# A change to a kernel

A Trainium2 kernel in raw Bass. Each change is traced through the code before it is run; then its result is given, and at the end why.

## The inputs

From the reference program:

~~~python
D_MODEL = 1024
BATCH = 1
SEQ = 512
DEPTH = 1
HEAD_DIM = 64
GRID_W = 64
NA_HEADS = 8
NA_WIN_ROWS = 8
NA_WIN_COLS = 16
NA_QCOL_BLOCK = 16
NA_KCOL_BLOCK = NA_QCOL_BLOCK + NA_WIN_COLS
DIL_CONFIGS = ((128, 1), (512, 4), (2048, 16))
DIL_HEADS_PER_GROUP = 4
DIL_N_GROUPS = len(DIL_CONFIGS)
DIL_QBLOCK = 64
ROT_DIM = HEAD_DIM // 4
ROPE_THETA = 500000.0
NA_WIDTH = NA_HEADS * HEAD_DIM
DIL_WIDTH = DIL_N_GROUPS * DIL_HEADS_PER_GROUP * HEAD_DIM
DIL_OUT_WIDTH = DIL_HEADS_PER_GROUP * HEAD_DIM
IN_WIDTH = 3 * NA_WIDTH + 3 * DIL_WIDTH + 2 * D_MODEL
PEER_HEADS = 8
PEER_NKEYS = 128
PEER_NEXPERTS = PEER_NKEYS * PEER_NKEYS
PEER_QDIM = 256
PEER_TOPK = 16
PEER_CHUNK = 256
PLE_DIM = 256
RMS_EPS = 1e-6
DEPTH_2 = 2
CHUNK = 64
N_EVEN = (DEPTH_2 + 1) // 2
N_ODD = DEPTH_2 // 2
DIFF_HEADS = 4
DIFF_HEAD_DIM = 64
DIFF_V_DIM = 2 * DIFF_HEAD_DIM
DIFF_WIDTH = DIFF_HEADS * DIFF_V_DIM
Q_BLOCK = 128
POOL_WINDOWS = (2, 4, 8, 16)
POOL_GROUPS = len(POOL_WINDOWS)
def setup_inputs(seed=0):
    out = dict(first_inputs(seed))
    for name, value in second_inputs(seed + 1).items():
        if name != "x":
            out[name + "_2"] = value
    return out
def setup_inputs(seed=0):
    import zlib
    import numpy as np
    out = dict(_drawn_inputs(seed))
    spreads = {}
    factors = {'qk_norm_dil': 2.931,
     'norm_ple': 3.419,
     'norm_final_2': 8.08,
     'ab_lambda_2': 3.387,
     'ab_subln_2': 5.201,
     'gla_b_gk_2': 3.288,
     'gla_norm_2': 27.522,
     'norm_ffn_2': 3.887}
    for name, (base, spread) in spreads.items():
        noise = np.random.default_rng([zlib.crc32(name.encode()), seed]).standard_normal(out[name].shape)
        drawn = base * np.exp(spread * noise) if base else spread * noise
        out[name] = jnp.asarray(drawn.astype(out[name].dtype))
    for name, factor in factors.items():
        out[name] = (out[name] * factor).astype(out[name].dtype)
    return out
~~~

## The kernel

This version passes the check below. Parts that the changes do not touch are left out, as marked.

~~~python
from contextlib import ExitStack
import concourse.bass as bass
from concourse import mybir
import numpy as np
F32 = mybir.dt.float32
F32R = mybir.dt.float32r
U32 = mybir.dt.uint32
I32 = mybir.dt.int32
ACT = mybir.ActivationFunctionType
ALU = mybir.AluOpType
AX = mybir.AxisListType
P = 128
T = 512
D = 1024
DC = D // P
# ... lines 16 to 18 left out
RING = 4
# ... lines 20 to 29 left out
GB = 64
# ... lines 31 to 46 left out
T_AB = T_PLE + 10
T_ABO = T_AB + 16
T_F0 = T_ABO + 8
T_GLA = T_F0 + 64
T_GLO = T_GLA + 24
T_F1 = T_GLO + 8
T_END = T_F1 + 64
U_TOP = 32
U_GATE = 64
U_REST = U_TOP + U_GATE
W_PLE = T_U
W_AB = W_PLE + 10
W_F0 = W_AB + 24
W_GLA = W_F0 + 32
W_F1 = W_GLA + 32
H_MIX = 8
# ... lines 63 to 68 stand in the diff
X_AB = X_PLE + DC
X_F0 = X_AB + 4 * DC
X_GLA = X_F0 + DC
X_F1 = X_GLA + 4 * DC
QK_BANK = [0, 1, 6, 7]
MS_BANK = [7, 7, 3, 7, 3, 3, 7, 3]
C_GAIN = 0
# ... lines 76 to 80 left out
C_EPS = 85
C_LAM = 96
C_END = 352
M_ID, M_D, M_256, M_128, M_64, M_ROT = range(6)
# ... lines 85 to 95 left out
def window():
    see = np.zeros((P, 3, GR, NB_WIN), bool)
    for kind, j in ((0, 0), (1, 1), (2, 3)):
# ... lines 99 to 150 left out
def program(nc, a, out, gates):
    with ExitStack() as ctx:
        sems = {}
        def S(name):
            if name not in sems:
                sems[name] = ctx.enter_context(nc.semaphore(name))
            return sems[name]
# ... lines 158 to 163 left out
        xT = sb("xT", [P, DC, T])
        hS = sb("hS", [P, 2, DC, T], F32R)
        ring_at = nc.sbuf_base
        ring = sb("ring", [P, RING, DC, P])
        rhigh = sb("rhigh", [P, RING, DC, P], F32R)
        mats = sb("mats", [P, 6, P])
        small = sb("small", [P, C_END])
        sq = sb("sq", [P, 2, T])
        std = sb("std", [P, 2, T])
        rstd = sb("rstd", [P, 2, T])
        ARENA = 28100
        arena_at = nc.sbuf_base
        arena = sb("arena", [P, ARENA])
        pb = ctx.enter_context(nc.psum_tensor("pb", [P, 8, 512], F32))
        rlow = over(ring_at, 0, [P, RING, DC, P], F32R)
        def mat(n):
            return mats[:, n, :]
        def col(c):
            return small[:, c:c + 1]
        class Area:
            def __init__(self, at=0):
                self.at = at
            def take(self, *dims, dt=F32):
                size = int(np.prod(dims))
                if dt is F32R:
                    v = over(arena_at, self.at, [P, *dims], dt)
                    self.at += size
                    return v[tuple(slice(None) for _ in range(len(dims) + 1))]
                v = arena[:, self.at:self.at + size]
                self.at += size
                assert self.at <= ARENA, self.at
                if dt is not F32:
                    v = v.bitcast(dt)
                if len(dims) == 1:
                    return v
                names = "abcd"[:len(dims)]
                left = " ".join(names)
                return v.rearrange(f"p ({left}) -> p {left}", **dict(zip(names[1:], dims[1:])))
# ... lines 202 to 219 left out
        A.at = at_work
# ... lines 221 to 223 left out
        mS = Area(0).take(2, DC, T, dt=F32R)
        B = Area(2 * DC * T)
        sig = B.take(2, 2, T)
        mt = B.take(2, 2, T)
        acts = nc.dram_tensor("acts", (NK, P, T), F32, kind="Internal").ap()
        actS = Area().take(2, 2, 8, T, dt=F32R)
        ga = Area(2 * 2 * 8 * T).take(2, T)
        C = Area()
        gbuf = C.take(2, P, GB)
        C2 = Area()
# ... lines 234 to 248 left out
        score = C.take(TT, PH, TOPK)
        gsum = C.take(TT * PH)
        at_ch = C.at
        chT = C.take(3, T)
        oh1 = C.take(8, P)
        oh2 = C.take(2, 8, P)
        ua = C.take(4, T)
# ... lines 256 to 261 stand in the diff
        et = E.take(2, T)
        F = Area()
        dq = F.take(4, T)
        dk = F.take(4, T)
        dv = F.take(4, T)
        du = F.take(4, T)
        dot = F.take(4, T)
        poolc = F.take(4, T)
        poolw = F.take(4, P)
        diffm = F.take(T)
        dsc = F.take(2, 2, T)
        dpt = F.take(2, T)
        st2 = F.take(2, 8)
# ... lines 275 to 280 stand in the diff
        lv = G.take(TT, D)
        at_sg = G.at
        lg = G.take(DC, T)
        lb = G.take(GH, T)
        latt = G.take(TT, GH, P)
        at_lev = G.at
        lqs = G.take(2, GH * T)
# ... lines 288 to 290 left out
        at_gw = G.at
        gkw = G.take(8, 16)
        gkwh = G.take(8, 16, dt=F32R)
        gkwl = Area(at_gw).take(8, 16, dt=F32R)
# ... lines 295 to 297 left out
        lz = Area(at_lev).take(4, T)
        la = Area(at_lev + 4 * T).take(4, T)
        loT = Area(at_lev + 8 * T).take(DC, T)
        lot = Area(at_lev + 4 * T).take(2, T)
        lkt = Area(at_gw).take(TT, GH, P)
        state = [b[:, :, :].rearrange("p a (b v) -> p (a b) v", v=256) for b in (sq, std)]
        block = ctx.enter_context(nc.Block())
        @block.sync
        def _(sp):
            sp.dma_start(xT[:, :, :], a["xT"]).then_inc(S("x_in"), 16)
            sp.dma_start(mats[:, :, :], a["c_mats"]).then_inc(S("consts"), 16)
            sp.dma_start(small[:, :], a["small"]).then_inc(S("consts"), 16)
            def tile(n, src):
                if n >= RING:
                    sp.wait_ge(S("tile_done"), n - RING + 1)
                sp.dma_start(ring[:, n % RING, :, :], src).then_inc(S(f"w{n % RING}"), 16)
# ... lines 314 to 333 left out
            sp.wait_ge(S("x_upd"), X_MIX)
# ... lines 335 to 344 left out
            def act_out(k):
                sp.wait_ge(S("e_read"), k + 1)
# ... lines 347 to 349 left out
            for k in range(NK):
# ... lines 351 to 363 left out
                if 114 <= k < 118:
                    j = k - 110
                    sp.wait_ge(S("e_raw"), j - 3)
                    act_in(j, j)
            def out_tile(g, j, r):
                n = T_V + 16 * j + r
                sp.wait_ge(S("tile_done"), g * 16 + (n - RING + 1))
                src = a["ev"][bass.ds(g * 16 + (16 * j + r // 8 * 8), 8), :, r % 8, :]
                sp.dma_start(ring[:, n % RING, :, :], src.rearrange("k p o -> p k o"))\
                    .then_inc(S(f"w{n % RING}"), 16)
# ... lines 374 to 378 left out
            for r in range(4):
                sp.wait_ge(S("e_raw"), r + 5)
                act_in(r, 8 + r)
            with sp.Fori(0, 7) as g:
                for r in range(16):
                    out_tile(g, 0, r + 4)
                    sp.wait_ge(S("e_raw"), g * 16 + (r + 9))
                    act_in(r, g * 16 + (r + 12))
            for r in range(12):
# ... lines 388 to 390 left out
                if r < 4:
                    sp.wait_ge(S("e_raw"), 121 + r)
                    act_in(r, 124 + r)
            tiles(T_PLE, T_PLE + RING, W_PLE)
            sp.wait_ge(S("x_upd"), X_PEER)
# ... lines 396 to 398 left out
            sp.wait_ge(S("x_upd"), X_PLE)
# ... lines 400 to 403 left out
            def ffn(layer, t0):
                src0 = (W_F0, W_F1)[layer]
                for i, (kind, j) in enumerate(ffn_tiles()):
                    tile(t0 + i, a["w"][src0 + j] if kind == "u" else down(layer, j // 8, j % 8))
            ffn(0, T_F0)
            tiles(T_GLA, T_GLA + 8, W_GLA)
            sp.wait_ge(S("x_upd"), X_F0)
# ... lines 411 to 416 left out
            for c in range(DC):
                sp.wait_ge(S("final_done"), c + 1)
                sp.dma_start(out[:, c, :], xT[:, c, :]).then_inc(S("stored"), 16)
            sp.wait_ge(S("stored"), 16 * DC)
        @block.gpsimd
        def _(gp):
            def split(s, n, g=0, step=0):
                gp.wait_ge(S("w_high"), g * step + rounded(n))
                gp.tensor_tensor(rlow[:, s, :, :], ring[:, s, :, :], rhigh[:, s, :, :].bitcast(F32),
                                 ALU.subtract).then_inc(S("w_split"), 1)
# ... lines 427 to 435 left out
            def keep(n):
                gp.wait_ge(S(f"w{n % RING}"), 16 * (n // RING + 1))
# ... lines 438 to 452 left out
            for gi in range(4):
# ... lines 454 to 462 left out
                gp.tensor_tensor(src, src, poolc[:, gi, :], ALU.mult).then_inc(S("pool_b"), 1)
                gp.wait_ge(S("pool_b"), gi + 1)
                gp.tensor_tensor(du[:, gi, :], src, du[:, gi, :], ALU.subtract).then_inc(S("pooled"), 1)
# ... lines 466 to 469 left out
        def _(pe):
            mm = pe.matmul
            def three(dst, a_high, a_low, b_high, b_low, start, stop):
                mm(dst, a_high, b_high, start=start, stop=False)
                mm(dst, a_high, b_low, start=False, stop=False)
                return mm(dst, a_low, b_high, start=False, stop=stop)
# ... lines 476 to 478 left out
            def norm(k):
                if k == 3:
                    pe.wait_ge(S("x_upd"), X_PLE)
                for c in range(DC):
                    pe.wait_ge(S("sq_done"), 8 * k + c + 1)
                    mm(pb[:, MS_BANK[k], :], mat(M_D), sq[:, c % 2, :], start=c == 0, stop=c == DC - 1)\
                        .then_inc(S("sq_used"), 1)
            def linear(n, bank, h=hS, hwait=None, chunks=range(DC)):
                w = slot(n)
                for i, c in enumerate(chunks):
                    if hwait is not None:
                        pe.wait_ge(S("h_done"), hwait + i + 1)
                    m = three(pb[:, bank, :], rhigh[:, w, c, :], rlow[:, w, c, :], h[:, 0, c, :], h[:, 1, c, :],
                              i == 0, i == DC - 1)
                m.then_inc(S("tile_done"), 1)
# ... lines 494 to 506 left out
            for i in range(22):
                if i < 20:
                    if i >= 3:
                        pe.wait_ge(S("qk_normed"), max(i - 3, 1))
                    linear(T_QKNA + i, QK_BANK[i % 4], hwait=0 if i == 0 else None)
# ... lines 512 to 526 left out
            for k, (tile0, tokens) in enumerate(pairs):
# ... lines 528 to 535 left out
                pe.sem_inc(S("tile_done"), 2)
# ... lines 537 to 609 left out
            for o in range(DC):
                b0 = (o % 2) * 4
                if o >= 2:
                    pe.wait_ge(S("h_raw"), H_MIX + o - 1)
                linear(T_GATE + 3 * o, b0)
                linear(T_GATE + 3 * o + 1, b0 + 1)
                w = slot(T_GATE + 3 * o + 2)
                for c in range(4):
                    mm(pb[:, b0 + 2, :], ring[:, w, c, :], naT[:, c, :], start=c == 0, stop=c == 3)
                for c in range(2):
                    m = mm(pb[:, b0 + 3, :], ring[:, w, 4 + c, :], dilT[:, c, :], start=c == 0, stop=c == 1)
                m.then_inc(S("tile_done"), 1)
            pe.wait_ge(S("h_raw"), H_MIX + 7)
            for o in range(DC):
                if o >= 4:
                    pe.wait_ge(S("x_upd"), o - 3)
                linear(T_OUT + o, o % 4, h=mS, hwait=H_MIX if o == 0 else None)
            norm(1)
            for i in range(PH + 1):
                if i < PH:
                    for half in range(2):
                        if i >= 2:
                            pe.wait_ge(S("q_copied"), 2 * (i - 2) + half + 1)
                        linear(T_QUERY + 2 * i + half, (0, 6)[i % 2] + half,
                               hwait=H_NORM[1] if i == 0 and half == 0 else None)
                if i >= 1:
                    s = i - 1
                    if s == 0:
                        pe.wait_ge(S("keys_in"), 32)
                    pe.wait_ge(S("q_copied"), 2 * s + 2)
                    if s >= 2:
                        pe.wait_ge(S("s_copied"), s - 1)
                    for half in range(2):
                        for t in range(TT):
                            m = mm(pb[:, 2 + 2 * (s % 2) + half, t * P:(t + 1) * P],
# ... lines 645 to 657 stand in the diff
                pe.wait_ge(S("w_split"), g * step + (n + 1))
                if c == 0:
                    pe.wait_ge(S("e_act"), g * step + (e + 8))
                pe.wait_ge(S("x_upd"), g * step + (x - 3))
                for k in range(8):
                    m = three(pb[:, 4 + c % 4, :], rhigh[:, n % RING, k, :], rlow[:, n % RING, k, :],
                              actS[:, half, 0, k, :], actS[:, half, 1, k, :], k == 0, k == 7)
                m.then_inc(S("tile_done"), 1)
            pe.wait_ge(S("s_copied"), 7)
            for k in range(U_TOP - 2):
                up(T_U + k, k)
            pe.wait_ge(S("gate_done"), 1)
            for n in range(3):
                for t in range(TT):
                    src = (choice[:, n, t, :] if n < 2 else
                           score[:, t, :, :].rearrange("p h k -> p (h k)"))
                    m = pe.transpose(pb[:, 4 + n, t * P:(t + 1) * P], src, mat(M_ID))
                m.then_inc(S("ch_turned"), 1)
            for k in range(U_TOP - 2, U_TOP):
                up(T_U + k, k)
            pe.wait_ge(S("ch_copied"), 3)
            for t in range(T):
# ... lines 680 to 684 left out
                mm(pb[:, 4 + (t // 4) % 4, (t % 4) * P:(t % 4 + 1) * P], oh2[:, t // 8 % 2, t % 8, :],
                   oh1[:, t % 8, :], start=True, stop=True).then_inc(S("oh_used"), 1)
                if t % 8 == 7:
                    up(T_U + U_TOP + t // 8, U_TOP + t // 8)
            for k in range(U_REST, NK):
                up(T_U + k, k)
# ... lines 691 to 696 left out
            for half in range(2):
                w = slot(T_PLE + 5 * half)
                if half:
                    pe.wait_ge(S("x_upd"), X_PEER + 4)
                for o in range(4):
                    if half == 0 and o == 3:
                        pe.wait_ge(S("std_done"), 3)
                    for c in range(2):
                        m = mm(pb[:, o, :], ring[:, w, o * 2 + c, :], pT[:, c, :], start=c == 0, stop=c == 1)
                m.then_inc(S("tile_done"), 1)
                for o in range(4):
                    if half == 1:
                        pe.wait_ge(S("e_sig"), o + 1)
                    linear(T_PLE + 5 * half + 1 + o, 4 + o, hwait=H_NORM[2] if half == 0 and o == 0 else None)
            norm(3)
            for i in range(8):
                if i >= 4:
                    pe.wait_ge(S("d_copied"), i - 3)
                linear(T_AB + i, i % 4, hwait=H_NORM[3] if i == 0 else None)
            for n in range(2 * TT):
# ... lines 717 to 720 left out
                if n % TT == TT - 1:
                    pe.wait_ge(S("dv_done"), n + 1)
                    pe.sem_inc(S("tile_done"), 2)
            for i in range(4):
                pe.wait_ge(S("d_copied"), 4 + i + 1)
                linear(T_AB + 12 + i, i)
            pe.wait_ge(S("d_copied"), 20)
            def diff_scores(s):
                i, h = divmod(s, 4)
                for e in range(2):
                    m = mm(pb[:, (s % 2) * 2 + e, 0:(i + 1) * P], dq[e * HD:(e + 1) * HD, h, i * P:(i + 1) * P],
                           dk[e * HD:(e + 1) * HD, h, 0:(i + 1) * P], start=True, stop=True)
                return m
            def diff_turn(s):
# ... lines 735 to 737 left out
                for b in range(i + 1):
                    m = pe.transpose(pb[:, 4 + s % 2, b * P:(b + 1) * P], dsc[:, s % 2, 0, b * P:(b + 1) * P],
                                     mat(M_ID))
                return m
            def diff_out(s):
                i, h = divmod(s, 4)
                for b in range(i + 1):
                    m = mm(pb[:, 6 + s % 2, 0:P], dv[:, b, h * P:(h + 1) * P], dpt[:, s % 2, b * P:(b + 1) * P],
                           start=b == 0, stop=b == i)
                return m
            attention(16, DIFF0, diff_scores, diff_turn, diff_out)
            for h in range(4):
                if h >= 2:
                    pe.wait_ge(S("do_std"), h - 1)
                    pe.wait_ge(S("h_raw"), H_CAT + 2 * h - 2)
                pe.wait_ge(S("do_sq"), h + 1)
                mm(pb[:, h % 2, :], mat(M_128), sq[:, h % 2, :], start=True, stop=True).then_inc(S("do_ms"), 1)
                pe.wait_ge(S("pooled"), h + 1)
                mm(pb[:, 2 + h % 2, :], poolw[:, h, :], du[:, h, :], start=True, stop=True)\
                    .then_inc(S("pool_mm"), 1)
            for o in range(DC):
                if o >= 4:
                    pe.wait_ge(S("x_upd"), X_PLE + o - 3)
                linear(T_ABO + o, 4 + o % 4, hwait=H_CAT if o == 0 else None,
                       chunks=[cat_chunk(n) for n in range(DC)])
            def ffn(k, layer, t0, x0):
# ... lines 764 to 771 stand in the diff
            norm(5)
            for i in range(8):
                if i >= 4:
                    pe.wait_ge(S("l_copied"), i - 3)
                linear(T_GLA + i, i % 4, hwait=H_NORM[5] if i == 0 else None)
            pe.wait_ge(S("gkw_split"), 1)
            for c in range(DC):
                m = three(pb[0:16, 4, :], gkwh[:, c, :], gkwl[:, c, :], hS[:, 0, c, :], hS[:, 1, c, :],
                          c == 0, c == DC - 1)
            m.then_inc(S("gk_low"), 1)
            for n in range(4 * TT):
# ... lines 783 to 786 left out
                if n % TT == TT - 1:
                    pe.wait_ge(S("lv_done"), n + 1)
                    pe.sem_inc(S("tile_done"), 2)
            pe.wait_ge(S("gkl_copied"), 1)
            pe.wait_ge(S("l_copied"), 8)
            for h in range(GH):
                m = mm(pb[:, h, :], gku[0:16, h * P:(h + 1) * P], gkl[0:16, :], start=True, stop=True)
            m.then_inc(S("gk_done"), 1)
            for i in range(8):
# ... lines 796 to 799 left out
                linear(T_GLA + 16 + i, 6 + i % 2)
# ... lines 801 to 806 left out
            for n in range(7):
# ... lines 808 to 816 left out
                for t in range(TT):
                    for h in range(GH):
                        at = slice(h * T + t * P, h * T + (t + 1) * P)
# ... lines 820 to 827 left out
            for c in range(NCH):
                t, p0 = c // 2, (c % 2) * CH
                if c < NCH - 1:
                    if c >= 2:
                        pe.wait_ge(S("state_done"), c)
                    for h in range(GH):
                        m = mm(pb[:, 2 + 2 * (c % 2) + h // 2, (h % 2) * 256:(h % 2 + 1) * 256],
# ... lines 835 to 840 left out
                for h in range(GH):
                    for v in range(2):
                        dst = pb[:, c % 2, (h * 2 + v) * CH:(h * 2 + v + 1) * CH]
                        mm(dst, lv[:, t, h * 256 + v * P:h * 256 + (v + 1) * P], latt[:, t, h, p0:p0 + CH],
                           start=True, stop=False)
                        m = mm(dst, state[c % 2][:, h, v * P:(v + 1) * P],
                               lqs[:, 0, h * T + c * CH:h * T + (c + 1) * CH], start=False, stop=True)
                m.then_inc(S("lo_done"), 1)
            for h in range(GH):
                for v in range(2):
                    pe.wait_ge(S("lo_sq"), 2 * h + v + 1)
                    m = mm(pb[:, 6 + h % 2, :], mat(M_256), sq[:, v, :], start=v == 0, stop=v == 1)
                    m.then_inc(S("lo_sqmm"), 1)
                if 1 <= h < 3:
                    pe.wait_ge(S("lo_std"), h)
            for o in range(DC):
                if o >= 4:
                    pe.wait_ge(S("x_upd"), X_F0 + o - 3)
                linear(T_GLO + o, o % 4, hwait=H_LO if o == 0 else None)
            ffn(6, 1, T_F1, X_GLA)
            norm(7)
        @block.scalar
# ... lines 863 to 869 stand in the diff
                for m in range(made[0], n + 1):
                    if m not in WHOLE:
                        part(m % RING, 16 * (m // RING + 1))
                made[0] = max(made[0], n + 1)
            def part(s, count):
                sc.wait_ge(S(f"w{s}"), count)
                sc.activation(rhigh[:, s, :, :], ring[:, s, :, :], ACT.Copy).then_inc(S("w_high"), 1)
            def norm(k, x_before):
                for c in range(DC):
                    g = 8 * k + c
                    if k == 0:
                        if c == 0:
                            sc.wait_ge(S("x_in"), 16)
                            sc.wait_ge(S("consts"), 32)
                    else:
                        sc.wait_ge(S("x_upd"), x_before - 7 + c)
                    if g >= 2:
                        sc.wait_ge(S("sq_used"), g - 1)
                    sc.activation(sq[:, c % 2, :], xT[:, c, :], ACT.Square).then_inc(S("sq_done"), 1)
                sc.wait_ge(S("sq_used"), 8 * k + 8)
                sc.activation(std[:, 0, :], pb[:, MS_BANK[k], :], ACT.Sqrt, bias=eps).then_inc(S("std_done"), 1)
                if k < 7:
                    parts([0, T_QUERY, T_PLE, T_AB, T_F0, T_GLA, T_F1][k] + 2)
                    for c in range(DC):
                        high(H_NORM[k] + c, hS[:, 0, c, :], sq[:, c % 2, :])
            norm(0, 0)
            for i in range(21):
                if i < 20:
                    parts(T_QKNA + i + 3)
                    sc.wait_ge(S("tile_done"), T_QKNA + i + 1)
                    if i >= 2:
                        sc.wait_ge(S("qk_ms"), i - 1)
                    sc.activation(sq[:, i % 2, :], pb[:, QK_BANK[i % 4], :], ACT.Square).then_inc(S("qk_sq"), 1)
                if i >= 1:
                    j = i - 1
                    sc.wait_ge(S("qk_ms"), j + 1)
                    if j == 0:
                        sc.wait_ge(S("rstd_done"), 1)
# ... lines 908 to 910 left out
                    sc.activation(std[:, j % 2, :], pb[:, 2 + j % 2, :], ACT.Sqrt,
                                  bias=col(C_EPS + 1) if query else eps,
                                  scale=64.0 if query else 1.0).then_inc(S("qk_std"), 1)
            for n in range(5 * TT):
# ... lines 915 to 920 left out
                sc.activation(dst, pb[:, 6 + n % 2, 0:2 * P], ACT.Copy).then_inc(S("v_copied"), 1)
# ... lines 922 to 947 left out
            for o in range(DC + 1):
                if o < DC:
                    for e in range(2):
                        parts(T_GATE + 3 * o + e + 3)
                        sc.wait_ge(S("tile_done"), T_GATE + 3 * o + e + 1)
# ... lines 953 to 961 left out
            for i in range(PH + 1):
                if i < PH:
                    for half in range(2):
                        parts(T_QUERY + 2 * i + half + 3)
                        sc.wait_ge(S("tile_done"), T_QUERY + 2 * i + half + 1)
# ... lines 967 to 979 left out
            def gelu(k):
                parts(T_U + k + 3)
                sc.wait_ge(S("tile_done"), T_U + k + 1)
                if k >= 4:
                    sc.wait_ge(S(f"a_out{k % 4}"), 16 * (k // 4))
                sc.activation(ua[:, k % 4, :], pb[:, k % 4, :], ACT.Gelu).then_inc(S("e_read"), 1)
            def act_high(e, half, k, g=0, step=0):
                sc.wait_ge(S("e_raw"), g * step + (e + 1))
                sc.activation(actS[:, half, 0, k, :], std[:, k % 2, :], ACT.Copy).then_inc(S("e_high"), 1)
# ... lines 989 to 995 left out
            for n in range(3):
                sc.wait_ge(S("ch_turned"), n + 1)
                sc.activation(chT[:, n, :], pb[:, 4 + n, :], ACT.Copy).then_inc(S("ch_copied"), 1)
            for k in range(U_TOP - 2, U_TOP):
                gelu(k)
            for q in range(T // 4):
# ... lines 1002 to 1005 left out
                t0 = 4 * q % GB
                src = pb[:, 4 + q % 4, :].rearrange("p (t i) -> p i t", i=P)
                sc.activation(gbuf[:, b % 2, :, t0:t0 + 4], src, ACT.Copy).then_inc(S("gb_copied"), 1)
# ... lines 1009 to 1016 left out
            with sc.Fori(0, 7) as g:
                for r in range(16):
                    m = T_V + r + 3
                    part(m % RING, g * 64 + 16 * (m // RING + 1))
                    if r % 8 == 0:
                        sc.wait_ge(S("tile_done"), g * 16 + (T_V + r))
                    act_high(8 + r, (r // 8 + 1) % 2, r % 8, g, 16)
            made[0] = T_V + 115
            for r in range(112, NK):
                parts(T_V + r + 3)
                if r < 120:
# ... lines 1028 to 1043 stand in the diff
                        act_high(e, j // 8 % 2, k)
            norm(2, X_PEER)
            for o in range(DC):
                parts(T_PLE + 4 + o + (o >= 4))
                sc.wait_ge(S("tile_done"), T_PLE + 2 + o + (o >= 4))
                if o >= 2:
                    sc.wait_ge(S("x_upd"), X_PEER + o - 1)
                sc.activation(esig[:, o % 2, :], pb[:, 4 + o % 4, :], ACT.Sigmoid).then_inc(S("e_sig"), 1)
            norm(3, X_PLE)
            for i in range(8):
                parts(T_AB + i + 3)
                sc.wait_ge(S("tile_done"), T_AB + i + 1)
                dst = dq[:, i, :] if i < 4 else dk[:, i - 4, :]
                sc.activation(dst, pb[:, i % 4, :], ACT.Copy, scale=0.125 if i < 4 else 1.0)\
                    .then_inc(S("d_copied"), 1)
            for n in range(2 * TT):
                if n % TT == 0:
                    parts(T_AB + 8 + 2 * (n // TT) + 3)
                sc.wait_ge(S("dv_done"), n + 1)
                h = n // TT * 2 * P
                sc.activation(dv[:, n % TT, h:h + 2 * P], pb[:, 4 + n % 4, 0:2 * P], ACT.Copy)\
                    .then_inc(S("d_copied"), 1)
            for i in range(4):
                parts(T_AB + 12 + i + 3)
                sc.wait_ge(S("tile_done"), T_AB + 12 + i + 1)
                sc.activation(du[:, i, :], pb[:, i, :], ACT.Copy).then_inc(S("d_copied"), 1)
            sc.wait_ge(S("lam_dot"), 1)
            sc.activation(lam[:, 2:4], lam[:, 0:2], ACT.Exp).then_inc(S("lam_exp"), 1)
            parts(T_ABO + 3)
            def diff_exp(s):
                w = (s // 4 + 1) * P
                for e in range(2):
                    v = dsc[:, s % 2, e, 0:w]
                    m = sc.activation(v, v, ACT.Exp, bias=st2[:, s % 2, 2 + e:3 + e],
                                      accum_out=st2[:, s % 2, 4 + e:5 + e])
                return m
            attention(16, DIFF0, diff_exp,
                      lambda s: sc.activation(dpt[:, s % 2, 0:(s // 4 + 1) * P],
                                              pb[:, 4 + s % 2, 0:(s // 4 + 1) * P], ACT.Copy))
            sc.wait_ge(S("at_out"), DIFF0 + 16)
            for h in range(4):
                if h >= 2:
                    sc.wait_ge(S("do_ms"), h - 1)
                sc.activation(sq[:, h % 2, :], dot[:, h, :], ACT.Square).then_inc(S("do_sq"), 1)
                sc.wait_ge(S("do_ms"), h + 1)
                if h >= 2:
                    sc.wait_ge(S("do_rstd"), h - 1)
                sc.activation(std[:, h % 2, :], pb[:, h % 2, :], ACT.Sqrt, bias=col(C_EPS + 2),
# ... lines 1092 to 1101 stand in the diff
                parts(T_GLA + i + 3)
                sc.wait_ge(S("tile_done"), T_GLA + i + 1)
                dst2 = lq[:, i, :] if i < 4 else lk[:, i - 4, :]
                sc.activation(dst2, pb[:, i % 4, :], ACT.Copy, scale=float(P ** -0.5) if i < 4 else 1.0)\
                    .then_inc(S("l_copied"), 1)
            sc.wait_ge(S("gk_low"), 1)
            sc.activation(gkl[0:16, :], pb[0:16, 4, :], ACT.Copy).then_inc(S("gkl_copied"), 1)
            for n in range(4 * TT):
                if n % TT == 0:
                    parts(T_GLA + 8 + 2 * (n // TT) + 3)
                sc.wait_ge(S("lv_done"), n + 1)
                h = n // TT * 2 * P
                sc.activation(lv[:, n % TT, h:h + 2 * P], pb[:, 6 + n % 2, 0:2 * P], ACT.Copy)\
                    .then_inc(S("lv_copied"), 1)
            sc.wait_ge(S("la_a"), 1)
            for h in range(GH):
                sc.activation(lz[:, h, :], pb[:, h, :], ACT.Abs, bias=col(C_BGK + h)).then_inc(S("lz_a"), 1)
            sc.wait_ge(S("lz_a"), 4)
            lzf = lz.rearrange("p h t -> p (h t)")
            sc.activation(lzf, lzf, ACT.Exp, scale=-1.0).then_inc(S("lz_b"), 1)
            sc.wait_ge(S("lz_b"), 1)
            sc.activation(lzf, lzf, ACT.Ln, bias=col(C_EPS + 3)).then_inc(S("lz_c"), 1)
            for i in range(8):
                parts(T_GLA + 16 + i + 3)
                sc.wait_ge(S("tile_done"), T_GLA + 16 + i + 1)
                sc.activation(lg[:, i, :], pb[:, 6 + i % 2, :], ACT.Silu).then_inc(S("lg_copied"), 1)
            parts(T_GLO + 3)
# ... lines 1129 to 1133 left out
            sc.activation(lkt.rearrange("p t h k -> p (t h k)"),
                          pb[:, 0:4, :].rearrange("p b n -> p (b n)"), ACT.Copy).then_inc(S("lkt_copied"), 1)
# ... lines 1136 to 1145 left out
            for c in range(NCH):
                sc.wait_ge(S("lo_done"), c + 1)
                sc.activation(loT[:, :, c * CH:(c + 1) * CH],
                              pb[:, c % 2, :].rearrange("p (v i) -> p v i", i=CH), ACT.Copy)\
                    .then_inc(S("lo_copied"), 1)
            sc.wait_ge(S("lo_copied"), NCH)
            for h in range(GH):
                for v in range(2):
                    if 2 * h + v >= 2:
                        sc.wait_ge(S("lo_sqmm"), 2 * h + v - 1)
                    sc.activation(sq[:, v, :], loT[:, 2 * h + v, :], ACT.Square).then_inc(S("lo_sq"), 1)
                sc.wait_ge(S("lo_sqmm"), 2 * h + 2)
                if h >= 2:
                    sc.wait_ge(S("lo_rstd"), h - 1)
# ... lines 1160 to 1166 stand in the diff
        def _(ve):
            def norm(k):
                ve.wait_ge(S("std_done"), k + 1)
                ve.reciprocal(rstd[:, 0, :], std[:, 0, :]).then_inc(S("rstd_done"), 1)
                ve.wait_ge(S("rstd_done"), k + 1)
                if k == 7:
                    for c in range(DC):
                        ve.scalar_tensor_tensor(xT[:, c, :], xT[:, c, :], col(C_GAIN + 8 * k + c), rstd[:, 0, :],
                                                ALU.mult, ALU.mult).then_inc(S("final_done"), 1)
                    return
                split(H_NORM[k],
                      lambda c, to: ve.scalar_tensor_tensor(to, xT[:, c, :], col(C_GAIN + 8 * k + c),
                                                            rstd[:, 0, :], ALU.mult, ALU.mult),
                      sq, lambda c: c, hS)
            def split(h0, write, tmp, chunk, dst):
                for c in range(DC + 1):
                    if c < DC:
                        if c >= 2:
                            ve.wait_ge(S("h_done"), h0 + c - 1)
                        write(c, tmp[:, c % 2, :]).then_inc(S("h_raw"), 1)
                    if c >= 1:
                        ve.wait_ge(S("h_high"), h0 + c)
                        ve.tensor_tensor(dst[:, 1, chunk(c - 1), :], tmp[:, (c - 1) % 2, :],
                                         dst[:, 0, chunk(c - 1), :].bitcast(F32), ALU.subtract).then_inc(S("h_done"), 1)
            norm(0)
            ve.wait_ge(S("rope_in"), 16)
            for i in range(22):
                if i < 20:
                    ve.wait_ge(S("qk_std"), i + 1)
                    if i == 0:
                        ve.wait_ge(S("h_done"), 8)
                    ve.reciprocal(rstd[:, i % 2, :], std[:, i % 2, :]).then_inc(S("qk_rstd"), 1)
# ... lines 1199 to 1261 left out
            def na_prob(s):
                ve.reciprocal(st1[:, s % 2, 6:8], st1[:, s % 2, 4:6]).then_inc(S("at_rsum"), 1)
# ... lines 1264 to 1283 left out
            def dil_prob(s):
                ve.reciprocal(st1[:, s % 2, 6:7], st1[:, s % 2, 4:5]).then_inc(S("at_rsum"), 1)
# ... lines 1286 to 1294 left out
            def merge(o, to):
                b0 = (o % 2) * 4
                ve.wait_ge(S("tile_done"), T_GATE + 3 * o + 3)
# ... lines 1298 to 1303 left out
            def add_x(c, bank):
                return ve.tensor_tensor(xT[:, c, :], pb[:, bank, :], xT[:, c, :], ALU.add)\
                    .then_inc(S("x_upd"), 1)
            for o in range(DC):
                ve.wait_ge(S("tile_done"), T_OUT + o + 1)
                add_x(o, o % 4)
            ve.wait_ge(S("x_upd"), X_MIX)
# ... lines 1311 to 1381 left out
            ve.tensor_tensor(cand.rearrange("p t n -> p (t n)")[:, 0:512]
# ... lines 1383 to 1385 left out
                             ALU.subtract).then_inc(S("gate_sub"), 1)
# ... lines 1387 to 1393 left out
            ve.reciprocal(gsum, gsum).then_inc(S("gate_sum"), 1)
# ... lines 1395 to 1399 left out
            for t in range(T):
# ... lines 1401 to 1406 left out
                ve.tensor_scalar(oh1[:, t % 8, :], iota, chT[:, 0, t:t + 1], chT[:, 2, t:t + 1],
                                 ALU.is_equal, ALU.mult).then_inc(S("oh_done"), 1)
            def act_low(e, half, k, g=0, step=0):
                ve.wait_ge(S("e_high"), g * step + (e + 1))
                ve.tensor_tensor(actS[:, half, 1, k, :], std[:, k % 2, :], actS[:, half, 0, k, :].bitcast(F32),
                                 ALU.subtract).then_inc(S("e_act"), 1)
            def gated(e, g=0):
                ve.wait_ge(S(f"a_in{e % 4}"), g * 64 + 16 * (e // 4 + 1))
                ve.wait_ge(S(f"g{e % 4}"), g * 64 + 16 * (e // 4 + 1))
                if e >= 2:
                    ve.wait_ge(S("e_act"), g * 16 + (e - 1))
                ve.tensor_tensor(std[:, e % 2, :], va_in[:, e % 4, :], gtile[:, e % 4, :], ALU.mult)\
                    .then_inc(S("e_raw"), 1)
            def add_down(n, x, g=0, step=0):
                ve.wait_ge(S("tile_done"), g * step + (n + 1))
                ve.wait_ge(S("x_upd"), g * step + (x - 7))
# ... lines 1423 to 1438 left out
            ve.wait_ge(S("x_upd"), X_PEER)
            norm(2)
            for o in range(DC):
# ... lines 1442 to 1445 left out
                ve.tensor_tensor(xT[:, o, :], xT[:, o, :], et[:, o % 2, :], ALU.add).then_inc(S("x_upd"), 1)
            ve.wait_ge(S("x_upd"), X_PLE)
# ... lines 1448 to 1454 left out
            ve.tensor_tensor(lam[:, 4:5], lam[:, 3:4], lam[:, 2:3], ALU.subtract).then_inc(S("lam_a"), 1)
# ... lines 1456 to 1464 left out
            def diff_prob(s):
                w = (s // 4 + 1) * P
                ve.reciprocal(st2[:, s % 2, 6:8], st2[:, s % 2, 4:6]).then_inc(S("at_rsum"), 1)
                ve.wait_ge(S("at_rsum"), DIFF0 + s + 1)
                v1, v2 = dsc[:, s % 2, 0, 0:w], dsc[:, s % 2, 1, 0:w]
                ve.tensor_scalar(v1, v1, st2[:, s % 2, 6:7], None, ALU.mult)
                ve.tensor_scalar(v2, v2, st2[:, s % 2, 7:8], lam[:, 5:6], ALU.mult, ALU.mult)\
# ... lines 1472 to 1478 left out
            def cat(n, to):
                h = n // 2
                if n % 2 == 0:
                    ve.wait_ge(S("do_std"), h + 1)
                    ve.reciprocal(rstd[:, h % 2, :], std[:, h % 2, :]).then_inc(S("do_rstd"), 1)
                    ve.wait_ge(S("do_rstd"), h + 1)
                    if h == 0:
                        ve.wait_ge(S("at_out"), DIFF0 + 16)
                    return ve.scalar_tensor_tensor(to, dot[:, h, :], col(C_SUBLN), rstd[:, h % 2, :],
                                                   ALU.mult, ALU.mult)
                ve.wait_ge(S("pool_mm"), h + 1)
# ... lines 1490 to 1515 stand in the diff
            ve.tensor_copy(gkwh, gkw).then_inc(S("gkw_high"), 1)
            ve.wait_ge(S("gkw_high"), 1)
            ve.tensor_tensor(gkwl, gkw, gkwh.bitcast(F32), ALU.subtract).then_inc(S("gkw_split"), 1)
            ve.memset(latt, 0.0)
            ve.wait_ge(S("gk_done"), 1)
            for h in range(GH):
                m = ve.tensor_scalar(la[:, h, :], pb[:, h, :], col(C_BGK + h), 0.0, ALU.add, ALU.min)
# ... lines 1523 to 1526 left out
            ve.tensor_tensor(laf, laf, lz.rearrange("p h t -> p (h t)"), ALU.subtract).then_inc(S("la_b"), 1)
            ve.wait_ge(S("la_b"), 1)
            ve.tensor_scalar(laf, laf, 1.0 / 16, None, ALU.mult).then_inc(S("la_c"), 1)
            ve.wait_ge(S("la_c"), 1)
            for h in range(GH):
                m = ve.tensor_tensor_scan(lb[:, h, :], scan, la[:, h, :], 0.0, ALU.mult, ALU.add)
# ... lines 1533 to 1538 left out
            ve.tensor_tensor(lks[:, 0, :].rearrange("p (n w) -> p n w", w=CH),
                             lbc[:, :, CH - 1:CH].to_broadcast([P, GH * NCH, CH]), lbc, ALU.subtract)\
# ... lines 1541 to 1545 left out
            ve.tensor_tensor(lks[:, 0, :], lks[:, 0, :], lkf, ALU.mult).then_inc(S("lkd_done"), 1)
# ... lines 1547 to 1557 left out
            for n in range(6):
# ... lines 1559 to 1570 left out
                ve.tensor_tensor(qb[:, :, 1, :], b[:, :, 1, :], ref, ALU.subtract).then_inc(S("lev_sub"), 1)
                ve.tensor_tensor(kb[:, :, 0, :], ref, b[:, :, 0, :], ALU.subtract).then_inc(S("lev_sub"), 1)
                ve.wait_ge(S("lev_exp"), 2 * n + 1)
                ve.tensor_tensor(qb[:, :, 1, :], qb[:, :, 1, :], halves(lqf)[:, :, 1, :], ALU.mult)
                ve.wait_ge(S("lev_exp"), 2 * n + 2)
                ve.tensor_tensor(kb[:, :, 0, :], kb[:, :, 0, :], halves(lkf)[:, :, 0, :], ALU.mult)\
# ... lines 1577 to 1582 left out
            ve.tensor_tensor(lqs[:, 0, :], lqs[:, 0, :], lqf, ALU.mult).then_inc(S("lqe_done"), 1)
            ve.memset(state[0], 0.0).then_inc(S("state_done"), 1)
            ve.wait_ge(S("ebl_done"), 1)
            for c in range(NCH - 1):
# ... lines 1587 to 1590 left out
                for h in range(GH):
                    m = ve.scalar_tensor_tensor(state[(c + 1) % 2][:, h, :], state[c % 2][:, h, :], ebl[:, h * NCH + c:h * NCH + c + 1],
                                                pb[:, 2 + 2 * (c % 2) + h // 2, (h % 2) * 256:(h % 2 + 1) * 256],
                                                ALU.mult, ALU.add)
                m.then_inc(S("state_done"), 1)
            def gated_heads(n, to):
                h = n // 2
                if n % 2 == 0:
                    ve.wait_ge(S("lo_std"), h + 1)
                    ve.reciprocal(rstd[:, h % 2, :], std[:, h % 2, :]).then_inc(S("lo_rstd"), 1)
                    ve.wait_ge(S("lo_rstd"), h + 1)
                ve.scalar_tensor_tensor(loT[:, n, :], loT[:, n, :], col(C_GLAN + n), rstd[:, h % 2, :],
                                        ALU.mult, ALU.mult).then_inc(S("lo_normed"), 1)
# ... lines 1604 to 1613 stand in the diff
           norm_ffn, peer_w_query, peer_sub_keys, peer_expert_u, peer_expert_v, norm_ple, w_ple_gate, w_ple,
           norm_mix_2, norm_ffn_2, norm_final_2, ab_w_in_2, ab_lambda_2, ab_subln_2, pool_w_2, pool_scale_2,
           ab_w_out_2, gla_w_in_2, gla_w_gk_up_2, gla_b_gk_2, gla_norm_2, gla_w_out_2, ffn_w1_2, ffn_w2_2):
    import concourse.bacc as bacc
    from concourse.bass_utils import run_bass_kernel_spmd
    def tiles(w, k=DC):
        w = np.asarray(w)
# ... lines 1621 to 1638 left out
    for k, v in enumerate(norms):
        small[:, C_GAIN + 8 * k:C_GAIN + 8 * k + 8] = columns(v)
# ... lines 1641 to 1652 left out
    at = np.arange(P)
# ... lines 1654 to 1683 left out
~~~

## The check

Each version is built for the chip and then run in the instruction-level simulator with its race detector on. The run must end, and the outputs must be finite and agree with the reference within bounds. A version can fail by a data race, a semaphore race, a deadlock, NaN or inf, wrong values, a read of memory that it has not written, or a refusal by the build. The simulator fills memory that was never written with NaN and refuses most reads of bytes that still belong to an earlier tile.

## Change 1, to the kernel above

~~~diff
--- before.py
+++ after.py
@@ -63,6 +63,7 @@
 H_CAT = 40
 H_LO = 64
 H_NORM = [0, 16, 24, 32, 48, 56, 72, 80]
+H_PLAIN = H_NORM[4]
 X_MIX = 8
 X_PEER = X_MIX + 16 * DC
 X_PLE = X_PEER + DC
@@ -256,6 +257,7 @@
         C.at = at_ch
         va_in = C.take(4, T)
         gtile = C.take(4, T)
+        hF = Area(ARENA - 2 * DC * T).take(2, DC, T, dt=F32R)
         E = Area()
         pT = E.take(2, T)
         esig = E.take(2, T)
@@ -275,6 +277,7 @@
         ptmp = F.take(2, T)
         lam = F.take(8)
         lamp = F.take(2, HD)
+        assert F.at <= ARENA - 2 * DC * T
         G = Area()
         lq = G.take(GH, T)
         lk = G.take(GH, T)
@@ -645,13 +648,13 @@
                                    qh[:, s % 2, half, t * P:(t + 1) * P], keys[:, half, :],
                                    start=True, stop=True)
                     m.then_inc(S("s_done"), 1)
-            def up(n, e, g=0, step=0):
+            def up(n, e, g=0, step=0, h=hS):
                 pe.wait_ge(S("w_split"), g * step + (n + 1))
                 if e >= 4:
                     pe.wait_ge(S("e_read"), g * step + (e - 3))
                 for c in range(DC):
-                    m = three(pb[:, e % 4, :], rhigh[:, n % RING, c, :], rlow[:, n % RING, c, :], hS[:, 0, c, :],
-                              hS[:, 1, c, :], c == 0, c == DC - 1)
+                    m = three(pb[:, e % 4, :], rhigh[:, n % RING, c, :], rlow[:, n % RING, c, :], h[:, 0, c, :],
+                              h[:, 1, c, :], c == 0, c == DC - 1)
                 m.then_inc(S("tile_done"), 1)
             def down(n, e, x, half, g=0, step=0):
                 c = (x - X_MIX) % 8
@@ -764,8 +767,10 @@
                 norm(k)
                 pe.wait_ge(S("h_done"), H_NORM[k] + 8)
                 for i, (kind, j) in enumerate(ffn_tiles()):
+                    if i == 3:
+                        pe.wait_ge(S("std_done"), k + 1)
                     if kind == "u":
-                        up(t0 + i, 128 + 32 * layer + j)
+                        up(t0 + i, 128 + 32 * layer + j, h=hF)
                     else:
                         down(t0 + i, 128 + 32 * layer + j // 8 * 8, x0 + j, j // 8 % 2)
             ffn(4, 0, T_F0, X_AB)
@@ -863,7 +868,7 @@
         def _(sc):
             eps = col(C_EPS)
             def high(n, dst, src):
-                sc.wait_ge(S("h_raw"), n + 1)
+                sc.wait_ge(S("h_raw"), n + 1 - (8 if n > H_PLAIN else 0))
                 sc.activation(dst, src, ACT.Copy).then_inc(S("h_high"), 1)
             made = [0]
             def parts(n):
@@ -1028,16 +1033,25 @@
                     if r == 112:
                         sc.wait_ge(S("tile_done"), T_V + r)
                     act_high(8 + r, 1, r % 8)
-            def hidden(t0, e0, func):
+            def norm_plain(k, x0, t0):
+                for c in range(DC):
+                    parts(t0 - 5 + c)
+                    sc.wait_ge(S("x_upd"), x0 - 7 + c)
+                    sc.activation(hF[:, 0, c, :], xT[:, c, :], ACT.Copy, scale=col(C_GAIN + 8 * k + c))\
+                        .then_inc(S("h_high"), 1)
+                    sc.wait_ge(S("sq_used"), 8 * k + c - 1)
+                    sc.activation(sq[:, c % 2, :], xT[:, c, :], ACT.Square).then_inc(S("sq_done"), 1)
+                sc.wait_ge(S("sq_used"), 8 * k + 8)
+                sc.activation(std[:, 0, :], pb[:, MS_BANK[k], :], ACT.Sqrt, bias=eps).then_inc(S("std_done"), 1)
+            def hidden(t0, e0):
                 for i, (kind, j) in enumerate(ffn_tiles()):
                     parts(min(t0 + i + 3, T_END - 1))
                     if kind == "v":
                         continue
                     e, k = e0 + j, j % 8
-                    sc.wait_ge(S("tile_done"), t0 + i + 1)
-                    if j >= 2:
-                        sc.wait_ge(S("e_raw"), e - 1)
-                    sc.activation(ga[:, j % 2, :], pb[:, j % 4, :], func).then_inc(S("e_read"), 1)
+                    sc.wait_ge(S("e_read"), e + 1)
+                    sc.wait_ge(S("e_act"), e - 1)
+                    sc.activation(std[:, j % 2, :], ga[:, j % 2, :], ACT.Square).then_inc(S("e_raw"), 1)
                     if k >= 1:
                         act_high(e - 1, j // 8 % 2, k - 1)
                     if k == 7:
@@ -1092,10 +1106,9 @@
                               scale=1.0 / (1.0 - LAM_INIT) ** 2).then_inc(S("do_std"), 1)
                 for n in ((), (0, 1), (2, 3), (4, 5, 6, 7))[h]:
                     high(H_CAT + n, hS[:, 0, cat_chunk(n), :], ptmp[:, n % 2, :])
-            parts(T_F0 + 2)
             def ffn(k, layer, t0, x0):
-                norm(k, x0)
-                hidden(t0, 128 + 32 * layer, ACT.Relu)
+                norm_plain(k, x0, t0)
+                hidden(t0, 128 + 32 * layer)
             ffn(4, 0, T_F0, X_AB)
             norm(5, X_F0)
             for i in range(8):
@@ -1160,7 +1173,6 @@
                 sc.activation(std[:, h % 2, :], pb[:, 6 + h % 2, :], ACT.Sqrt, bias=eps).then_inc(S("lo_std"), 1)
                 for n in ((), (0, 1), (2, 3), (4, 5, 6, 7))[h]:
                     high(H_LO + n, hS[:, 0, n, :], lot[:, n % 2, :])
-            parts(T_F1 + 2)
             ffn(6, 1, T_F1, X_GLA)
             norm(7, X_F1)
         @block.vector
@@ -1490,26 +1502,34 @@
                 return ve.tensor_scalar(to, pb[:, 2 + h % 2, :], col(C_POOL + h), None, ALU.mult)
             ve.wait_ge(S("pooled"), 4)
             split(H_CAT, cat, ptmp, cat_chunk, hS)
-            for o in range(DC):
-                ve.wait_ge(S("tile_done"), T_ABO + o + 1)
-                add_x(o, 4 + o % 4)
-            def ffn(k, layer, t0, x0):
-                ve.wait_ge(S("x_upd"), x0)
-                norm(k)
+            def low_plain(k, c):
+                ve.wait_ge(S("h_high"), H_NORM[k] + c + 1)
+                ve.scalar_tensor_tensor(hF[:, 1, c, :], xT[:, c, :], col(C_GAIN + 8 * k + c),
+                                        hF[:, 0, c, :].bitcast(F32), ALU.mult, ALU.subtract).then_inc(S("h_done"), 1)
+            def ffn(k, layer, t0, x0, bank0):
+                for o in range(DC):
+                    ve.wait_ge(S("tile_done"), t0 - DC + o + 1)
+                    add_x(o, bank0 + o % 4)
+                    if o >= 1:
+                        low_plain(k, o - 1)
+                low_plain(k, DC - 1)
+                ve.wait_ge(S("std_done"), k + 1)
+                ve.reciprocal(rstd[:, 0, :], std[:, 0, :]).then_inc(S("rstd_done"), 1)
+                ve.wait_ge(S("rstd_done"), k + 1)
                 for i, (kind, j) in enumerate(ffn_tiles()):
                     e = 128 + 32 * layer + j
                     if kind == "v":
                         add_down(t0 + i, x0 + j)
                         continue
-                    ve.wait_ge(S("e_read"), e + 1)
-                    ve.wait_ge(S("e_act"), e - 1)
-                    ve.tensor_tensor(std[:, j % 2, :], ga[:, j % 2, :], ga[:, j % 2, :], ALU.mult)\
-                        .then_inc(S("e_raw"), 1)
+                    ve.wait_ge(S("tile_done"), t0 + i + 1)
+                    ve.wait_ge(S("e_raw"), e - 1)
+                    ve.scalar_tensor_tensor(ga[:, j % 2, :], pb[:, j % 4, :], 0.0, rstd[:, 0, :],
+                                            ALU.max, ALU.mult).then_inc(S("e_read"), 1)
                     if j % 8 >= 1:
                         act_low(e - 1, j // 8 % 2, j % 8 - 1)
                     if j % 8 == 7:
                         act_low(e, j // 8 % 2, 7)
-            ffn(4, 0, T_F0, X_AB)
+            ffn(4, 0, T_F0, X_AB, 4)
             ve.wait_ge(S("x_upd"), X_F0)
             norm(5)
             ve.wait_ge(S("gk_in"), 48)
@@ -1604,10 +1624,7 @@
                 ve.wait_ge(S("lo_normed"), n + 1)
                 return ve.tensor_tensor(to, loT[:, n, :], lg[:, n, :], ALU.mult)
             split(H_LO, gated_heads, lot, lambda n: n, hS)
-            for o in range(DC):
-                ve.wait_ge(S("tile_done"), T_GLO + o + 1)
-                add_x(o, o % 4)
-            ffn(6, 1, T_F1, X_GLA)
+            ffn(6, 1, T_F1, X_GLA, 0)
             ve.wait_ge(S("x_upd"), X_F1)
             norm(7)
 def kernel(x, p, norm_mix, w_in, qk_norm_na, na_rel_bias, qk_norm_dil, w_branch_na, w_branch_dil, w_out,
~~~

### Trace

1. The hunks in order.
- Constants: `H_PLAIN = H_NORM[4]` = 48.
- Arena: new `hF`, F32R, 2*8*512 = 8192 words at 28100-8192 = 19908. An assert on `F.at` is added.
- PE `up`: new operand source `h`. PE `ffn`: at `i == 3` a wait on `std_done`; ups read `hF`.
- Scalar `high`: the `h_raw` target drops by 8 for n > 48.
- Scalar `norm_plain`: writes `hF[:, 0]`, `sq` and `std[:, 0]`, calls `parts(t0 - 5 + c)`, waits `x_upd` and `sq_used`. `hidden` now squares `ga` into `std`, incrementing `e_raw`.
- Scalar: `parts(T_F0 + 2)` and `parts(T_F1 + 2)` are removed.
- Vector: `low_plain` writes `hF[:, 1]`; add_x moves inside `ffn`; the relu and the scale by `rstd` read PSUM banks 0-3 into `ga`, incrementing `e_read`.

2. Space. F adds up as six areas of 2048 = 12288, poolw 512, diffm 512, dsc 2048, dpt 1024, st2 16, ptmp 1024, lam 8, lamp 128: 17560 words. The assert limit is 19908, so it holds. `hF` ends at 28100 exactly. `actS` ends at 16384 and `ga` at 17408, both below 19908. In the second ffn, `loT` starts at 16384+4096 = 20480 if GH is 4, so it overlaps `hF`. The first `hF` write there waits `x_upd >= X_GLA - 7`, which needs a T_GLO tile. PE finishes that one only with `hwait=H_LO`, after the vector splits that read `loT`. That closes.

3. Does the `h_raw` shift count correctly? Norm 4 adds none, so `h_raw` stays at 48. Norm 5's first write makes 49, and `high(56)` waits 57-8 = 49. H_LO: `high(64)` waits 57, and norm 5 left 56. Both agree. `h_high` and `h_done` still gain 8 each in a plain norm, so the split's waits keep their numbers.

4. Is bank 3 reused too soon in ffn(4)? MS_BANK[4] is 3, and tile i = 3 writes bank 3. `pe.wait_ge(S("std_done"), k + 1)` waits 5, and norm 4's Sqrt is the fifth increment. ffn(6) uses bank 7, while the T_GLO outputs use banks 0-3. The same wait stands before any down into bank 7, if the left-out `ffn_tiles` opens with ups, as the bank use suggests. No fault here.

5. The swapped roles of `ga` and `std`. At e = 128 vector waits `e_raw >= 127` and writes ga[0]; scalar waits `e_read >= 129` and `e_act >= 127`, then writes std[0]. The reciprocal that read std[0] was waited through `rstd_done` before the `e_read` increment. At e = 130 vector waits `e_raw >= 129`, so the square of 128 has read ga[0]. Scalar waits `e_act >= 129`, so act_low(128) has read std[0]. Vector takes one PSUM tensor and one SBUF tensor, which is legal. The values also fit: relu(u)*rstd squared equals relu(u*rstd) squared for a positive rstd.

6. Now the scalar order that replaces `parts(T_F0 + 2)`. Before attention stands `parts(T_ABO + 3)`, so `made[0]` is T_ABO+4 there. Could the left-out attention code make later tiles? Tile T_ABO+4 is loaded only after `sp.wait_ge(S("tile_done"), n - RING + 1)` = T_ABO+1. That count needs linear(T_ABO), which waits for H_CAT results that scalar's `high` calls produce after attention. Making it earlier would block the kernel on itself, so T_ABO+3 is the last tile made when `norm_plain(4, X_AB, T_F0)` begins.

7. With t0 = T_F0 = T_ABO+8, `parts(t0 - 5 + c)` gives:
- c = 0: parts(T_ABO+3), nothing new.
- c = 1: T_ABO+4.
- c = 2: T_ABO+5.
- c = 3: T_ABO+6.
- c = 4: T_ABO+7.
Up to c = 2 the tile loads can be met: T_ABO+5 needs `tile_done >= T_ABO+2`, two finished output tiles.

8. The waits in the same iterations, with k = 4. `sq_used` is 32 after norms 0-3; the other mean-square matmuls on `sq` count on `do_ms`, `qk_ms` or `lo_sqmm`.
- c = 0: `x_upd >= X_AB - 7` = X_PLE+1, met by add_x(0). `sq_used >= 31`, met. Square into sq[0], `sq_done` 33.
- c = 1: `x_upd >= X_PLE+2`, met. `sq_used >= 32`, met. Square into sq[1], `sq_done` 34.
- c = 2: parts makes T_ABO+5, `x_upd >= X_PLE+3`, the Copy into `hF`, then `sc.wait_ge(S("sq_used"), 8 * k + c - 1)` = 33.

9. Who raises `sq_used` to 33? Only PE's norm(4): `mm(pb[:, MS_BANK[k], :], ...).then_inc(S("sq_used"), 1)`. In PE's program norm(4) is the first statement of `ffn(4, 0, T_F0, X_AB)`, which stands after the whole loop `for o in range(DC): ... linear(T_ABO + o, 4 + o % 4, ...)`. The diff leaves that loop in place and interleaves no norm matmul with it. So 33 requires T_ABO+6 and T_ABO+7 to be issued first.

10. Can PE pass linear(T_ABO+6) without scalar? `linear` reads `rhigh[:, w, c, :]` and `rlow[:, w, c, :]` for that tile. `rhigh` is written only by scalar's `part`, and `rlow` by gpsimd's `split`, which waits `w_high`. The body of `slot` is left out, but `up` shows the form: `w_split >= n + 1`. The tile is rounded only at c = 3, after the blocked wait at c = 2. It cannot belong to WHOLE, since linear consumes both of its parts.

11. The cycle on every schedule: scalar at c = 2 waits for `sq_used` 33; PE must finish T_ABO+6 and T_ABO+7 before norm(4); T_ABO+6 needs `w_split` from gpsimd; gpsimd needs `w_high` for it; scalar increments that only at c = 3. Vector offers no way out: add_x(6) waits `tile_done` of T_ABO+6+1, and low_plain(5) only feeds `h_done`. The Sync queue can load T_ABO+6 into its ring slot, but no other engine rounds it.

12. The removed line closed exactly this gap: `parts(T_F0 + 2)` before the norm rounded every T_ABO tile before any `sq_used` wait. Step 7's schedule would be sound only if the squares were not held two deep behind a PE norm that starts after tile 7. ffn(6) repeats the shape: T_F1 = T_GLO+8, `parts(t0 - 3)` reaches T_GLO+5 at c = 2, and `sq_used >= 49` needs norm(6) after linear(T_GLO+7). It is never reached.

13. Weighing. Space, `h_raw` counts, bank 3 and the `ga`/`std` handover close on printed lines. The cycle in step 11 depends on no timing, only on the order of scalar's and PE's own queues. `slot` is the one unseen piece, and without its wait the kernel would read unrounded tiles. The forecast is that the run stops in the T_ABO output projection, with scalar at c = 2 of norm 4 and PE at T_ABO+6, a deadlock.

Verdict before the run: it deadlocks (chance of passing: 3 in 100).

### Result

The version was refused by the build.

~~~text
AssertionError: SBUF tensor s_over4_52 offset=194832 not aligned to 32
  line 1697, in kernel: program(nc, aps, out, gate_table)
  line 260, in program: hF = Area(ARENA - 2 * DC * T).take(2, DC, T, dt=F32R)
  line 190, in take: v = over(arena_at, self.at, [P, *dims], dt)
  line 164, in over: return nc.alloc_sbuf_tensor_at(f"s_over{placed[0]}", shape, dt, offset=base + 4 * words)
~~~

## Trying a fix

The message refuses the view for `hF` because byte offset 194832 is not a multiple of 32. The offset is `base + 4 * words`. Words are 28100 - 8192 = 19908, or 79632 bytes, so the base is 115200, a multiple of 32; 79632 leaves 16. The added `hF` line counts back from `ARENA`, which is not a multiple of 8. Step 2 counted space, not alignment. The start must round down to 19904: `hF` then ends at 28096, inside the arena, and other areas stay put. The `F.at` assert must use the same start. The build stopped before the deadlock of step 11, which also stands: all eight output tiles must be rounded before scalar waits for `sq_used` 33 or 49. Making them at `c == 2` supplies that in both calls of `norm_plain`.

~~~diff
--- before.py
+++ after.py
@@ -258,5 +258,5 @@
         va_in = C.take(4, T)
         gtile = C.take(4, T)
-        hF = Area(ARENA - 2 * DC * T).take(2, DC, T, dt=F32R)
+        hF = Area(ARENA // 8 * 8 - 2 * DC * T).take(2, DC, T, dt=F32R)
         E = Area()
         pT = E.take(2, T)
@@ -278,5 +278,5 @@
         lam = F.take(8)
         lamp = F.take(2, HD)
-        assert F.at <= ARENA - 2 * DC * T
+        assert F.at <= ARENA // 8 * 8 - 2 * DC * T
         G = Area()
         lq = G.take(GH, T)
@@ -1036,5 +1036,5 @@
             def norm_plain(k, x0, t0):
                 for c in range(DC):
-                    parts(t0 - 5 + c)
+                    parts(t0 - 1 if c == 2 else t0 - 5 + c)
                     sc.wait_ge(S("x_upd"), x0 - 7 + c)
                     sc.activation(hF[:, 0, c, :], xT[:, c, :], ACT.Copy, scale=col(C_GAIN + 8 * k + c))\
~~~

The view starts at byte 194816, a multiple of 32, and F's 17560 words stay below 19904. At `c == 2`, loading T_F0-1 needs `tile_done` T_ABO+4, which only the first four output tiles supply. Vector reaches add_x(3) with the two `h_high` increments already given, so PE can reach norm(4). Calls at c = 3 and 4 make nothing, and c = 5 to 7 reach T_F0+2. The risk left is an overlap or semaphore order resting on left-out lines. Chance of passing: 82 in 100.

The patched version passed the check.

The run confirms that the aligned start is accepted and that the patched version finishes with correct values; it was not run on a chip. The patch cures both faults, though no run tested the `parts` hunk alone. The third Copy into `hF` now follows the rounding of three tiles, so part of the change's overlap of tile making with the norm is given up. PE's output loop, where step 9 finds no norm matmul, is another possible place to mend.

## Why change 1 failed

The rule of 32 bytes for an SBUF tensor's offset comes from the message. The Trainium skill's page on SBUF asks only for a multiple of the element size for an operand, so the builder's rule on tensors is stricter. Before the change no view was placed by counting back from `ARENA`, as far as the printed lines show.

The second fault has its own rule, from the code: each engine follows its own program order, so a wait may not stand before work of the same engine that the awaited increment needs. `parts(T_F0 + 2)` and `parts(T_F1 + 2)` had kept to it.

On a chip. The build refuses this version, so no program exists and nothing reaches a chip.

The trace in hindsight. Step 2 is where the fault was missed. It took the start of `hF` that step 1 computed correctly, and checked only that the area fits and overlaps nothing live, which it does. Whether the start was aligned was never tested.

`mS = Area(0).take(2, DC, T, dt=F32R)` already places a tensor at `arena_at` itself in the passing kernel. Under a 32-byte rule that base must be aligned, so any later start must be a multiple of 8 words; the start that was used leaves 4. Step 13 counts space as closed on that check alone, and its forecast that the version reaches a run and stops there in a deadlock is false. It also calls `slot` the one unseen piece, but the body of `over`, which places `hF` and where the build stopped, is left out too, as is `ffn_tiles`, on which step 4 leans.

The cycle in steps 8 to 11 follows from the printed lines together with the wait that step 10 infers for the left-out `slot`. It was never run, because the build stops first. The patched version removes it by making the tiles up to `t0 - 1` at `c == 2`, ahead of the blocked wait; its pass agrees with that reading but does not show by itself that the cycle was there.

To carry over. When a change places a new tensor at a hand-computed SBUF offset, especially one measured down from the end of an area, reduce the byte offset modulo 32 as well as checking that it fits. Do this before tracing run-time order, since a refused build comes first. Then trace the order all the same, since a refused build can hide a deadlock behind it.
